# A change to a kernel

A Trainium2 kernel in Tile. Each change is traced through the code before it is run; then its result is given, and at the end why.

## The inputs

From the reference program:

~~~python
D_MODEL = 1024
BATCH = 1
SEQ = 1024
DEPTH = 1
CHUNK = 64
GMLP_BLOCK = 128
GMLP_GROUPS = 4
GMLP_WIDTH = D_MODEL
GMLP_GROUP_DIM = GMLP_WIDTH // GMLP_GROUPS
SB_HEADS = 16
SB_HEAD_DIM = 64
SB_WIDTH = SB_HEADS * SB_HEAD_DIM
SB_QBLOCK = 128
D_FF = 2816
N_BRANCHES = 2
D_IN = 2 * GMLP_WIDTH + 3 * SB_WIDTH + N_BRANCHES * D_MODEL
EPS = 1e-6
kernel_name = "hybrid_gmlp_stickbreaking_macaron_block"
_drawn_inputs = setup_inputs
def setup_inputs(seed: int = 0) -> dict:
    key = jax.random.key(seed)
    ks = jax.random.split(key, 24)
    f32 = jnp.float32
    def nrm(k, shape, fan_in):
        return jax.random.normal(k, shape, f32) * (fan_in ** -0.5)
    def gain(k, shape):
        return 1.0 + 0.05 * jax.random.normal(k, shape, f32)
    L = DEPTH
    return {
        "x": jax.random.normal(ks[0], (BATCH, SEQ, D_MODEL), f32),
        "ff1_norm": gain(ks[1], (L, D_MODEL)),
        "ff1_w_gate": nrm(ks[2], (L, D_MODEL, D_FF), D_MODEL),
        "ff1_w_up": nrm(ks[3], (L, D_MODEL, D_FF), D_MODEL),
        "ff1_w_down": nrm(ks[4], (L, D_FF, D_MODEL), D_FF),
        "mix_norm": gain(ks[5], (L, D_MODEL)),
        "w_in": nrm(ks[6], (L, D_MODEL, D_IN), D_MODEL),
        "b_gate": 0.05 * jax.random.normal(ks[7], (L, N_BRANCHES * D_MODEL), f32),
        "gmlp_ln_g": gain(ks[8], (L, GMLP_GROUPS, GMLP_GROUP_DIM)),
        "gmlp_ln_b": 0.05 * jax.random.normal(ks[9], (L, GMLP_GROUPS, GMLP_GROUP_DIM), f32),
        "gmlp_w_s": nrm(ks[10], (L, GMLP_GROUPS, GMLP_BLOCK, GMLP_BLOCK), GMLP_BLOCK),
        "gmlp_b_s": 1.0 + 0.1 * jax.random.normal(ks[11], (L, GMLP_GROUPS, GMLP_BLOCK), f32),
        "w_branch_a": nrm(ks[12], (L, GMLP_WIDTH, D_MODEL), GMLP_WIDTH),
        "w_branch_b": nrm(ks[13], (L, SB_WIDTH, D_MODEL), SB_WIDTH),
        "w_out": nrm(ks[14], (L, D_MODEL, D_MODEL), D_MODEL),
        "ff2_norm": gain(ks[15], (L, D_MODEL)),
        "ff2_w_gate": nrm(ks[16], (L, D_MODEL, D_FF), D_MODEL),
        "ff2_w_up": nrm(ks[17], (L, D_MODEL, D_FF), D_MODEL),
        "ff2_w_down": nrm(ks[18], (L, D_FF, D_MODEL), D_FF),
        "final_norm": gain(ks[19], (D_MODEL,)),
    }
def setup_inputs(seed=0):
    import zlib
    import numpy as np
    out = dict(_drawn_inputs(seed))
    spreads = {}
    factors = {'b_gate': 5.74, 'gmlp_ln_g': 4.546, 'gmlp_ln_b': 4.081, 'ff2_norm': 3.284}
    for name, (base, spread) in spreads.items():
        noise = np.random.default_rng([zlib.crc32(name.encode()), seed]).standard_normal(out[name].shape)
        drawn = base * np.exp(spread * noise) if base else spread * noise
        out[name] = __import__('jax').numpy.asarray(drawn.astype(out[name].dtype))
    for name, factor in factors.items():
        out[name] = (out[name] * factor).astype(out[name].dtype)
    return out
~~~

## The kernel

This version passes the check below. Parts that the changes do not touch are left out, as marked.

~~~python
from contextlib import ExitStack
import concourse.bass as bass
import concourse.tile as tile
from concourse import mybir
from concourse.masks import make_identity
F32 = mybir.dt.float32
F32R = mybir.dt.float32r
AF = mybir.ActivationFunctionType
ALU = mybir.AluOpType
PSUM = bass.MemoryType.PSUM
P = 128
S = 1024
D = 1024
DFF = 2816
NK = D // P
NT = S // P
HALF = 512
NHEAD = 16
HD = 64
EPS = 1e-6
XNB = 5
GAT = 4
KPB, BTB, WTB, DVB = 3, 6, 3, 4
FCH = 2
C_U, C_V, C_Q, C_K, C_VV, C_GA, C_GB = 0, 1024, 2048, 3072, 4096, 5120, 6144
class Kernel:
    def __init__(self, ctx, tc, a, out):
        self.tc, self.nc, self.a, self.out, self.ctx = tc, tc.nc, a, out, ctx
        pool = lambda name, bufs, **k: ctx.enter_context(tc.tile_pool(name=name, bufs=bufs, **k))
        self.dram = pool("dram", 1, space=bass.MemoryType.DRAM)
        self.const = pool("const", 1)
        self.hp = pool("hp", 4)
    def mixer_psum(self, tag, name):
        bufs = {"p0": 3, "p1": 2, "p2": 2, "p3": 1}[tag]
        return self.ps.tile([P, HALF], F32, tag=tag, bufs=bufs, name=name)
    def load_w(self, src, a, b, early=False):
        nc = self.nc
        raw = self.wp.tile([P, 1024], F32, tag="raw", bufs=2, name="raw")
        nc.sync.dma_start(out=raw.rearrange("p (a b) -> p a b", a=a), in_=src)
        wr = self.wp.tile([P, 2, 1024], F32R, tag="wr", bufs=3, name="wr")
        nc.scalar.copy(wr[:, 0, :], raw)
        (nc.gpsimd if early else nc.vector).tensor_tensor(wr[:, 1, :], raw, wr[:, 0, :].bitcast(F32), op=ALU.subtract)
        v = wr.rearrange("p t (a b) -> p t a b", a=a)
        return v[:, 0], v[:, 1]
    def load_cols(self, w, c0, kt0=0, nk=NK, n=P, early=False):
        src = w[kt0 * P:(kt0 + nk) * P, c0:c0 + n].rearrange("(k p) c -> p k c", p=P)
        return self.load_w(src, nk, n, early)
    def mm3(self, ps, lh, ll, rh, rl, first, last):
        mm = self.nc.tensor.matmul
        mm(ps, lhsT=lh, rhs=rh, start=first, stop=False)
        mm(ps, lhsT=lh, rhs=rl, start=False, stop=False)
        mm(ps, lhsT=ll, rhs=rh, start=False, stop=last)
    def split(self, hi, lo, src):
        self.nc.scalar.copy(hi, src)
        self.nc.vector.tensor_tensor(lo, src, hi.bitcast(F32), op=ALU.subtract)
    def proj_t(self, tag, wh, wl, half, rhs=None):
        ps = self.psum(tag, "pj")
        for k in range(NK):
            rh, rl = rhs(k, half) if rhs else (self.h[half][part][:, k, :] for part in range(2))
            self.mm3(ps, wh[:, k, :], wl[:, k, :], rh, rl, k == 0, k == NK - 1)
        return ps
    def proj_halves(self, *ws):
        ps = [self.psum("p0", "pj") for _ in ws]
        for q in range(2):
            qs = slice(q * 256, q * 256 + 256)
            for o, (wh, wl) in zip(ps, ws):
                for k in range(NK):
                    self.mm3(o[:, qs], wh[:, k, :], wl[:, k, :], *(self.h[0][part][:, k, qs] for part in range(2)), k == 0, k == NK - 1)
        return ps
    def utile(self, name, dt=F32, shape=(P, HALF)):
        return self.up.tile(list(shape), dt, tag="u", name=name)
    def gtile(self, name, dt=F32):
        return self.gp.tile([P, HALF], dt, tag="v", bufs=8, name=name)
    def rstd(self, x2):
        nc = self.nc
        ss = self.np_.tile([P, 2], F32, tag="ss", name="ss")
        sq = self.psum("p3", "sq")
        for i in range(2):
            nc.scalar.activation(sq, x2[i], AF.Square, accum_out=ss[:, i:i + 1])
        r = self.np_.tile([P, 2], F32, tag="rs", name="rs")
        nc.vector.tensor_scalar(r[:, 0:1], ss[:, 0:1], ss[:, 1:2], 1.0 / D, op0=ALU.add, op1=ALU.mult)
        nc.vector.tensor_scalar(r[:, 0:1], r[:, 0:1], EPS, None, op0=ALU.add)
        nc.gpsimd.tensor_tensor(r[:, 1:2], r[:, 0:1], self.neghalf, op=ALU.pow)
# ... lines 84 to 94 stand in the diff
    def gain(self, g):
        t = [self.utile("gain") for _ in range(2)]
        for i in range(2):
            self.nc.sync.dma_start(out=t[i], in_=g[i * HALF:(i + 1) * HALF].partition_broadcast(P))
# ... lines 99 to 111 stand in the diff
            self.split(o[0], o[1], ps.rearrange("p (k c) -> p k c", k=4))
    def form(self, pool, tag, bufs, src):
        f = pool.tile([P, 2, HALF], F32R, tag=tag, bufs=bufs, name=tag)
        self.split(f[:, 0, :], f[:, 1, :], src)
        return f
    def sums(self, tile, a11, a12, a21, a22):
        tt = self.nc.vector.tensor_tensor
        s1, s2, s3, s4 = (tile() for _ in range(4))
        tt(s1, a21, a22, op=ALU.add)
        tt(s2, s1, a11, op=ALU.subtract)
        tt(s3, a11, a21, op=ALU.subtract)
        tt(s4, a12, s2, op=ALU.subtract)
        return s1, s2, s3, s4
    def mm3f(self, ps, lh, ll, rh, rl, first, last):
        mm = self.nc.tensor.matmul
        mm(ps, lhsT=lh, rhs=rh, start=first, stop=False, skip_group_check=True)
# ... lines 128 to 140 stand in the diff
                nc.sync.dma_start(out=x, in_=xsrc[t * P:(t + 1) * P, :])
                return x
# ... lines 143 to 153 stand in the diff
                    for k in range(4):
# ... lines 155 to 234 stand in the diff
                        uhi, ulo = tile("act", 5), tile("act", 5)
                        tt(uhi, d, v, op=ALU.add)
# ... lines 237 to 343 stand in the diff
            half, c = t // 4, (t % 4) * P
            ps = self.psum(tags[t % 2], "pd")
            for k in range(FCH):
                ah, al = act[k, half]
                self.mm3(ps, ah[:, c:c + P], al[:, c:c + P], wds[i][0][:, k, :], wds[i][1][:, k, :], k == 0, k == FCH - 1)
            nc.vector.tensor_tensor(x[t][i], ps, x[t][i], op=ALU.add)
        if after is None:
            for i in range(2):
                for t in range(NT):
                    piece(t, i)
        else:
            for t in range(NT):
                for i in range(2):
                    piece(t, i)
                after(t)
    def attention(self, ap, ydram):
        nc, w_in = self.nc, self.a["w_in"][0]
        def proj_v(quad):
            units = [self.load_cols(w_in, C_VV + quad * 256, kt0, 4, 256) for kt0 in (0, 4)]
            vt = []
            for t in range(NT):
                half, c = t // 4, (t % 4) * P
                ps = self.psum("p1", "pv")
                for k in range(NK):
                    wh, wl = units[k // 4]
                    hh, hl = (self.h[half][part][:, k, c:c + P] for part in range(2))
                    self.mm3(ps[:, :256], hh, hl, wh[:, k % 4, :], wl[:, k % 4, :], k == 0, k == NK - 1)
                pool = ap if quad % 2 else self.gp
                v = pool.tile([P, 4, 2, HD], F32R, tag="v", bufs=8, name="v")
                self.split(v[:, :, 0, :], v[:, :, 1, :], ps[:, :256].rearrange("p (h d) -> p h d", h=4))
                vt.append(v)
            return vt
        def proj_qk(pair):
            lo, hi = slice(0, HD), slice(HD, P)
            kl = [ap.tile([P, S], F32R, tag="kl", bufs=3, name="kl") for _ in range(2)]
            q = [ap.tile([P, S], F32R, tag="q", bufs=3, name="q") for _ in range(2)]
            kh = [ap.tile([P, S], F32R, tag="kh", bufs=3, name="kh") for _ in range(2)]
            wh, wl = self.load_cols(w_in, C_Q + pair * P)
            for half in range(2):
                cs = slice(half * HALF, (half + 1) * HALF)
                ps = self.proj_t("p1", wh, wl, half)
                for e, (own, other) in enumerate(((lo, hi), (hi, lo))):
                    self.split(q[e][own, cs], q[e][other, cs], ps[own, :])
            wh, wl = self.load_cols(w_in, C_K + pair * P)
            for half in range(2):
                cs = slice(half * HALF, (half + 1) * HALF)
                ps = self.proj_t("p1", wh, wl, half)
                for e, (own, other) in enumerate(((lo, hi), (hi, lo))):
                    self.split(kh[e][own, cs], kl[e][own, cs], ps[own, :])
                    for k in (kh[e], kl[e]):
                        nc.sync.dma_start(out=k[other, cs].bitcast(F32), in_=k[own, cs].bitcast(F32))
            return [(q[e], kh[e], kl[e]) for e in range(2)]
        def head(hd, q, kh, kl, vt):
            hq, e = hd % 4, hd % 2
            own = slice(e * HD, e * HD + HD)
            other = slice(HD - e * HD, P - e * HD)
            for c in range(4):
                if c % 2 == 0:
                    av = self.psum("p3", "av")
                wts = []
                for b in (2 * c, 2 * c + 1):
                    kend = (b + 1) * P
                    kp = ap.tile([P, S], F32, tag="kp", bufs=KPB, name="kp")
                    bts = []
                    for s0 in range(0, kend, HALF):
                        n = min(HALF, kend - s0)
                        z = self.psum("p0", "z")
                        nc.tensor.matmul(z[:, :n], lhsT=q[:, b * P:(b + 1) * P], rhs=kh[:, s0:s0 + n], start=True, stop=False)
                        nc.tensor.matmul(z[:, :n], lhsT=q[:, b * P:(b + 1) * P], rhs=kl[:, s0:s0 + n], start=False, stop=True)
                        bt = ap.tile([P, HALF], F32, tag="bt", bufs=BTB, name="bt")
                        nc.scalar.activation(kp[:, s0:s0 + n], z[:, :n], AF.Sigmoid, scale=-(HD ** -0.5))
                        nc.scalar.activation(bt[:, :n], z[:, :n], AF.Sigmoid, scale=HD ** -0.5)
                        bts.append(bt)
                    dk = kp[:, b * P:kend]
                    db = bts[-1][:, (b % 4) * P:(b % 4 + 1) * P]
                    for d, fill in ((dk, 1.0), (db, 0.0)):
                        nc.gpsimd.affine_select(d, d, pattern=[[-1, P]], compare_op=ALU.is_gt, fill=fill, base=0, channel_multiplier=1)
                    rev = kp[:, 0:kend][:, ::-1]
                    nc.vector.tensor_tensor_scan(rev, rev, rev, 1.0, op0=ALU.mult, op1=ALU.bypass)
                    for i, bt in enumerate(bts):
                        n = min(HALF, kend - 1 - i * HALF)
                        eng = nc.vector if i == 1 and b >= DVB else nc.gpsimd
                        eng.tensor_tensor(bt[:, :n], bt[:, :n], kp[:, i * HALF + 1:i * HALF + 1 + n], op=ALU.mult)
                    wts.append(bts)
                ac = (c % 2) * 256
                for j0 in range(0, 2 * c + 2, 2):
                    diag = j0 == 2 * c
                    n = 384 if diag else 512
                    tr = self.psum("p2", "tr")
# ... lines 433 to 439 left out
                    wt = ap.tile([P, 2, HALF], F32R, tag="wt", bufs=WTB, name="wt")
                    self.split(wt[:, 0, :n], wt[:, 1, :n], tr[:, :n])
                    for jj in range(2):
                        lhs = vt[j0 + jj][:, hq].rearrange("p t d -> p (t d)")
                        o0 = P if diag and jj == 1 else 0
                        for part in range(2):
                            nc.tensor.matmul(
                                av[:, ac + o0:ac + 256], lhsT=lhs, rhs=wt[:, part, jj * 256:jj * 256 + 256 - o0],
                                start=j0 + jj + part == 0, stop=diag and jj == 1 and part == 1,
                            )
                if c % 2 == 1:
                    cs = slice((c // 2) * HALF, (c // 2 + 1) * HALF)
                    y = ap.tile([P, HALF], F32, tag="y", bufs=1, name="y")
                    nc.scalar.copy(y[own, :], av[other, :])
                    nc.vector.tensor_tensor(y[own, :], av[own, :], y[own, :], op=ALU.add)
                    nc.sync.dma_start(out=ydram[hd * HD:(hd + 1) * HD, cs], in_=y[own, :])
# ... lines 456 to 458 left out
        for pair in range(npair):
            for e in range(2):
                head(2 * pair + e, *qk[pair][e], vts[pair // 2])
            if pair % 2 == 1 and pair + 1 < npair:
                vts[pair // 2 + 1] = proj_v(pair // 2 + 1)
            if pair + 1 < npair:
                qk[pair + 1] = proj_qk(pair + 1)
    def gmlp(self, bs):
        nc, a, w_in = self.nc, self.a, self.a["w_in"][0]
        def uv_part(g):
# ... lines 469 to 473 left out
            for b in range(NT):
                if b == 4:
                    u_part(g, 0, ut)
                ps = self.psum("p1", "pv")
                half, c = b // 4, (b % 4) * P
                for k in range(NK):
                    wh, wl = units[k // 4]
                    hh, hl = (self.h[half][part][:, k, c:c + P] for part in range(2))
                    self.mm3(ps[:, :256], hh, hl, wh[:, k % 4, :], wl[:, k % 4, :], k == 0, k == NK - 1)
                vg = self.np_.tile([P, 256], F32, tag="xn", bufs=XNB, name="vg")
                nc.scalar.activation(vg, ps[:, :256], AF.Gelu)
                st = self.np_.tile([P, 6], F32, tag="st", bufs=2, name="st")
                nc.vector.bn_stats(st, vg)
                mv = self.np_.tile([P, 4], F32, tag="mv", bufs=2, name="mv")
                nc.vector.bn_aggr(mv[:, 0:2], st)
                nc.vector.tensor_scalar(mv[:, 2:3], mv[:, 1:2], EPS, None, op0=ALU.add)
                nc.gpsimd.tensor_tensor(mv[:, 3:4], mv[:, 2:3], self.neghalf, op=ALU.pow)
                nc.vector.tensor_scalar(vg, vg, mv[:, 0:1], mv[:, 3:4], op0=ALU.subtract, op1=ALU.mult)
                nc.vector.tensor_tensor(vg, vg, lg[:, 0, :], op=ALU.mult)
                nc.vector.tensor_tensor(vg, vg, lg[:, 1, :], op=ALU.add)
                v = self.utile("vl", F32R, (P, 2, 256))
                self.split(v[:, 0, :], v[:, 1, :], vg)
                vl.append(v)
            u_part(g, 1, ut)
            return vl, ut
        def u_part(g, i, ut):
            wh, wl = self.load_cols(w_in, C_U + g * 256 + i * P)
            for half in range(2):
                ps = self.proj_t("p0", wh, wl, half)
                ut[i, half] = self.utile("ut")
                nc.scalar.activation(ut[i, half], ps, AF.Gelu)
        def mixing(g):
            raw = self.np_.tile([P, P], F32, tag="xn", bufs=XNB, name="wsraw")
            nc.sync.dma_start(out=raw, in_=a["gmlp_w_s"][0, g])
            ps = self.psum("p2", "wst")
            nc.tensor.transpose(ps[:, :P], raw, self.ident)
            wt = self.utile("wm", F32R, (P, 2, P))
            self.split(wt[:, 0, :], wt[:, 1, :], ps[:, :P])
            nc.vector.memset(wt[64:P, :, 0:64].bitcast(F32), 0.0)
            return wt
        pa = {}
        for g in range(4):
            wm = mixing(g)
            vl, ut = uv_part(g)
            ya = {}
            for half in range(2):
                for i in range(2):
                    ps = self.psum("p2", "sm")
                    for b in range(4):
                        vh, vlo = (vl[half * 4 + b][:, part, i * P:(i + 1) * P] for part in range(2))
                        self.mm3(ps[:, b * P:(b + 1) * P], vh, vlo, wm[:, 0, :], wm[:, 1, :], True, True)
                    pv = ps.rearrange("p (b t) -> p b t", b=4)
                    nc.vector.tensor_tensor(pv, pv, bs[:, g:g + 1, :].broadcast_to([P, 4, P]), op=ALU.add)
                    nc.vector.tensor_tensor(ps, ps, ut[i, half], op=ALU.mult)
                    ya[i, half] = self.utile("yah", F32R), self.utile("yal", F32R)
                    self.split(*ya[i, half], ps)
            for c in range(2):
                wh, wl = self.load_cols(a["w_branch_a"][0], c * HALF, 2 * g, 2, HALF)
                for d in range(4 * c, 4 * c + 4):
                    ds = slice((d - 4 * c) * P, (d - 4 * c + 1) * P)
                    for half in range(2):
                        ps = self.psum("p0", "pa")
                        for i in range(2):
                            self.mm3(ps, wh[:, i, ds], wl[:, i, ds], *ya[i, half], i == 0, i == 1)
                        if g == 0:
                            pa[d, half] = self.utile("pa")
                            nc.vector.tensor_copy(pa[d, half], ps)
                        else:
                            nc.vector.tensor_tensor(pa[d, half], ps, pa[d, half], op=ALU.add)
        return pa
    def run(self):
        nc, tc, a, ctx = self.nc, self.tc, self.a, self.ctx
        self.ident = self.const.tile([P, P], F32, name="ident")
        make_identity(nc, self.ident)
        self.neghalf = self.const.tile([P, 1], F32, name="neghalf")
        nc.vector.memset(self.neghalf, -0.5)
        bgate = self.const.tile([P, 16], F32, name="bgate")
        xmid = self.dram.tile([S, D], F32, name="xmid")
        xres = self.dram.tile([S, D], F32, name="xres")
        ydram = self.dram.tile([D, S], F32, name="ydram")
# ... lines 554 to 563 stand in the diff
            pool = lambda name, bufs, **k: mixer.enter_context(tc.tile_pool(name=name, bufs=bufs, reuse_waits="tile", **k))
            self.wp, self.gp, self.ps = pool("wp", 3), pool("gp", 8), pool("ps", 2, space=PSUM)
# ... lines 566 to 574 stand in the diff
    def mixer(self, xmid, xres, ydram, bgate):
        nc, tc, a = self.nc, self.tc, self.a
        w_in = a["w_in"][0]
        nc.sync.dma_start(out=bgate, in_=a["b_gate"][0].rearrange("(c p) -> p c", p=P))
        with tc.tile_pool(name="attn", bufs=2, reuse_waits="tile") as ap:
            self.attention(ap, ydram)
        with tc.tile_pool(name="u2", bufs=42, reuse_waits="tile") as self.up, tc.tile_pool(name="np2", bufs=3, reuse_waits="tile") as self.np_:
            def gate(col, row, d, tag="p0", early=False):
                gh, gl = self.load_cols(w_in, col + d * P)
                out = []
                for half in range(2):
                    ps = self.proj_t(tag, gh, gl, half)
                    out.append(self.gtile("gate") if early else self.utile("gate"))
                    nc.scalar.activation(out[half], ps, AF.Sigmoid, bias=bgate[:, row + d:row + d + 1])
                return out
            ga = {d: gate(C_GA, 0, d, "p1", True) for d in range(GAT)}
            bs = self.utile("bs", F32, (P, 4, P))
            nc.sync.dma_start(out=bs.rearrange("p g t -> p (g t)"), in_=a["gmlp_b_s"][0].rearrange("g t -> (g t)").partition_broadcast(P))
            ma = self.gmlp(bs)
            for d in range(NK):
                g = ga.pop(d) if d in ga else gate(C_GA, 0, d, "p1", True)
                for half in range(2):
                    nc.vector.tensor_tensor(ma[d, half], ma[d, half], g[half], op=ALU.mult)
            gb = {}
            yb = [[], None]
            def load_y(k, half, hi, lo):
                raw = self.np_.tile([P, HALF], F32, tag="xn", bufs=XNB, name="yraw")
                nc.sync.dma_start(out=raw, in_=ydram[k * P:(k + 1) * P, half * HALF:(half + 1) * HALF])
                self.split(hi, lo, raw)
            for d in range(NK):
                gb[d, 0], gb[d, 1] = gate(C_GB, NK, d, "p0", d < NK // 2)
                yb[0].append((self.utile("ybh", F32R), self.utile("ybl", F32R)))
                load_y(d, 0, *yb[0][d])
            yb[1] = [self.hp.tile([P, NK, HALF], F32R, tag="h", name=f"yb{part}") for part in range(2)]
            for k in range(NK):
                load_y(k, 1, *(yb[1][part][:, k, :] for part in range(2)))
            yrhs = lambda k, half: yb[0][k] if half == 0 else (yb[1][part][:, k, :] for part in range(2))
            m = {}
            for d in range(NK):
                wh, wl = self.load_cols(a["w_branch_b"][0], d * P)
                for half in range(2):
                    ps = self.proj_t("p0", wh, wl, half, yrhs)
                    nc.vector.tensor_tensor(ps, ps, gb[d, half], op=ALU.mult)
                    nc.vector.tensor_tensor(ps, ps, ma[d, half], op=ALU.add)
                    mh, ml = self.utile("mh", F32R), (self.gtile if d < NK // 2 else self.utile)("ml", F32R)
                    self.split(mh, ml, ps)
                    m[d, half] = mh, ml
            x = [[None, None] for _ in range(NT)]
            for t in range(NT):
                for i in range(2):
                    x[t][i] = self.utile("x")
                    nc.sync.dma_start(out=x[t][i], in_=xmid[t * P:(t + 1) * P, i * HALF:(i + 1) * HALF])
            def after2(t):
                for i in range(2):
                    nc.sync.dma_start(out=xres[t * P:(t + 1) * P, i * HALF:(i + 1) * HALF], in_=x[t][i])
            for c0 in range(0, NK, FCH):
                wds = []
                for i in range(2):
                    wds.append(self.load_cols(a["w_out"][0], i * HALF, c0, FCH, HALF))
                act = {(k, half): m[c0 + k, half] for k in range(FCH) for half in range(2)}
                self.down(x, act, wds, after2 if c0 + FCH == NK else None, ("p1", "p1") if c0 + FCH == NK else ("p0", "p1"))
_INS = [
    "x", "ff1_norm", "ff1_w_gate", "ff1_w_up", "ff1_w_down", "mix_norm", "w_in", "b_gate", "gmlp_ln_g", "gmlp_ln_b",
    "gmlp_w_s", "gmlp_b_s", "w_branch_a", "w_branch_b", "w_out", "ff2_norm", "ff2_w_gate", "ff2_w_up", "ff2_w_down",
    "final_norm",
]
def kernel(**inputs):
    import numpy as np
    import concourse.bacc as bacc
    from concourse.bass_utils import run_bass_kernel_spmd
    nc = bacc.Bacc("TRN2", target_bir_lowering=False, num_devices=1)
    arrays, args = {}, {}
    for name in _INS:
        v = np.ascontiguousarray(inputs[name])
        arrays[f"in_{name}_dram"] = v
        args[name] = nc.dram_tensor(f"in_{name}_dram", v.shape, mybir.dt.from_np(v.dtype), kind="ExternalInput").ap()
    out = nc.dram_tensor("out_dram", (1, S, D), F32, kind="ExternalOutput").ap()
    with tile.TileContext(nc, schedule_with_timeline_sim=True) as tc, ExitStack() as ctx:
# ... lines 653 to 655 left out
~~~

## The check

Each version is built for the chip and then run in the instruction-level simulator with its race detector on. The run must end, and the outputs must be finite and agree with the reference within bounds. A version can fail by a data race, a semaphore race, a deadlock, NaN or inf, wrong values, a read of memory that it has not written, or a refusal by the build. The simulator fills memory that was never written with NaN and refuses most reads of bytes that still belong to an earlier tile. Tile gives a tile its slot at its first write; tiles of one tag take their slots in the order in which the code first writes them, while other ready work may be reordered; a deadlock over slots is found when the kernel is built. The race detector takes semaphore waits and drains, with what follows from them, as order. Queue order serves between TensorE's matmuls and transposes, except in the row-tile case below; on another engine it does not order a compute instruction's write after an earlier compute instruction's read, whatever the distance. It also counts as data races, when nothing orders them, two engines on one PSUM bank and 32-partition quadrant, reads included; two matmuls from different row tiles of one tiling mode into one bank and quadrant; and two Pool instructions in which different Q7 cores both read or both write the same 16 partitions, the cores being counted from each operand's start partition. A wait on an engine's compute instruction covers its earlier compute instructions. Most reads of SBUF or PSUM bytes last written under another tensor's name are refused, padding included.

## Change 1, to the kernel above

~~~diff
--- before.py
+++ after.py
@@ -84,11 +84,12 @@
         return r[:, 1:2]
     def normed(self, x, gain, tiles, offload):
         nc = self.nc
-        if offload:
-            nc.gpsimd.tensor_tensor(tiles[1], x[1], gain[1], op=ALU.mult)
+        far = [i for i in range(2) if i >= 2 - offload]
+        for i in far:
+            nc.gpsimd.tensor_tensor(tiles[i], x[i], gain[i], op=ALU.mult)
         r = self.rstd(x)
         for i in range(2):
-            if offload and i == 1:
+            if i in far:
                 nc.scalar.activation(tiles[i], tiles[i], AF.Copy, scale=r)
             else:
                 nc.vector.scalar_tensor_tensor(tiles[i], x[i], r, gain[i], op0=ALU.mult, op1=ALU.mult)
@@ -99,13 +100,13 @@
         return t
     def new_h(self):
         return [[self.hp.tile([P, NK, HALF], F32R, tag="h", name=f"h{half}{part}") for part in range(2)] for half in range(2)]
-    def norm_t(self, x, t, gain, h, split=True):
+    def norm_t(self, x, t, gain, h, offload=1):
         nc = self.nc
         half, c = t // 4, (t % 4) * P
         xns = [self.np_.tile([P, HALF], F32, tag="xn", bufs=XNB, name="xn") for _ in range(2)]
-        self.normed(x[t], gain, xns, split)
+        self.normed(x[t], gain, xns, offload)
         for i, xn in enumerate(xns):
-            ps = self.psum("p2" if split else ("p2", "p1")[i], "nt")
+            ps = self.psum("p2", "nt")
             for k in range(4):
                 nc.tensor.transpose(ps[:, k * P:(k + 1) * P], xn[:, k * P:(k + 1) * P], self.ident)
             o = [h[half][part][:, i * 4:i * 4 + 4, c:c + P] for part in range(2)]
@@ -128,13 +129,12 @@
         mm(ps, lhsT=lh, rhs=rl, start=False, stop=False, skip_group_check=True)
         mm(ps, lhsT=ll, rhs=rh, start=False, stop=last, skip_group_check=True)
     def right_forms(self, xsrc, gain_src, tp):
-        nc, tt = self.nc, self.nc.vector.tensor_tensor
+        nc, tt, pt = self.nc, self.nc.vector.tensor_tensor, self.nc.gpsimd.tensor_tensor
         names = ("B11", "B21", "T2", "T1", "T3", "T4", "B22")
         T = {n: (self.hp if i < 4 else tp).tile([P, 4, 2, HALF], F32R, tag="h", name=n) for i, n in enumerate(names)}
         with self.tc.tile_pool(name="pre", bufs=1, reuse_waits="tile") as pre:
             tmp = lambda tag, bufs: pre.tile([P, HALF], F32, tag=tag, bufs=bufs, name=tag)
             self.np_ = pre
-            xs = []
             gain = pre.tile([P, D], F32, tag="gain", name="gain")
             def load(t):
                 x = pre.tile([P, D], F32, tag="xr", bufs=2, name="xr")
@@ -143,11 +143,12 @@
             keep = {}
             nxt = load(0)
             nc.sync.dma_start(out=gain, in_=gain_src.partition_broadcast(P))
+            cut = lambda y: [y[:, i * HALF:(i + 1) * HALF] for i in range(2)]
+            r3 = lambda y: y.rearrange("p (k c) -> p k c", k=4)
             for t in range(NT):
                 x, nxt = nxt, load(t + 1) if t + 1 < NT else None
-                xn = [tmp("xn", 3) for _ in range(2)]
-                cut = lambda y: [y[:, i * HALF:(i + 1) * HALF] for i in range(2)]
-                self.normed(cut(x), cut(gain), xn, t >= 4)
+                xn = [tmp("xn", 4) for _ in range(2)]
+                self.normed(cut(x), cut(gain), xn, 0)
                 n = []
                 for i in range(2):
                     ps = self.psum("ps", "nt")
@@ -155,80 +156,83 @@
                         nc.tensor.transpose(ps[:, k * P:(k + 1) * P], xn[i][:, k * P:(k + 1) * P], self.ident)
                     n.append(ps)
                 c = (t % 4) * P
-                r3 = lambda y: y.rearrange("p (k c) -> p k c", k=4)
-                def put(name, src):
-                    o = T[name]
-                    self.split(o[:, :, 0, c:c + P], o[:, :, 1, c:c + P], r3(src))
+                def put(name, src, sub):
+                    hi, lo = T[name][:, :, 0, c:c + P], T[name][:, :, 1, c:c + P]
+                    nc.scalar.copy(hi, r3(src))
+                    sub(lo, r3(src), hi.bitcast(F32), op=ALU.subtract)
+                    return hi.bitcast(F32), lo.bitcast(F32)
                 if t < 4:
                     for i, name in enumerate(("B11", "B21")):
-                        put(name, n[i])
+                        hi, lo = put(name, n[i], tt)
                         keep[i, t] = tmp("keep", 8)
-                        nc.scalar.copy(keep[i, t], n[i])
+                        pt(r3(keep[i, t]), hi, lo, op=ALU.add)
                 else:
-                    t1, t2, t3, t4 = (tmp("t", 3) for _ in range(4))
+                    t1, t2, t3, t4 = (tmp("t", 4) for _ in range(4))
                     b12 = tmp("b12", 1)
                     tt(t1, n[0], keep[0, t - 4], op=ALU.subtract)
                     nc.scalar.copy(b12, n[0])
-                    put("T1", t1)
                     tt(t2, n[1], t1, op=ALU.subtract)
-                    put("T2", t2)
+                    put("T2", t2, tt)
+                    put("T1", t1, pt)
                     tt(t3, n[1], b12, op=ALU.subtract)
-                    put("T3", t3)
-                    put("B22", n[1])
+                    put("T3", t3, pt)
+                    put("B22", n[1], tt)
                     tt(t4, t2, keep[1, t - 4], op=ALU.subtract)
-                    put("T4", t4)
+                    put("T4", t4, pt)
         return T
     def ffn(self, xsrc, gain_src, wg, wu, wd, before, after):
         nc, tc, tt = self.nc, self.tc, self.nc.vector.tensor_tensor
-        nff, nj = DFF // P, DFF // P // 2
-        aform = {n: self.dram.tile([nj * P, HALF], F32, name=f"{self.stage}_{n}") for n in ("A11", "A12", "A22", "S1", "S2", "S3", "S4")}
-        t2dram = self.dram.tile([nj * P, HALF], F32, name=f"{self.stage}_t2")
+        nff, nj, nhead = DFF // P, DFF // P // 2, 4
+        scratch = {n: self.dram.tile([nj * P, D], F32, name=f"{self.stage}_{n}") for n in ("a11a12", "s2s1", "s3s4", "a22t4", "t2t1", "t3")}
+        def dst(n, j, i=None):
+            cs = slice(0, D) if i is None else slice(i * HALF, (i + 1) * HALF)
+            return scratch[n][j * P:(j + 1) * P, cs]
+        cut = lambda y: [y[:, i * HALF:(i + 1) * HALF] for i in range(2)]
         with ExitStack() as outer:
             fps = outer.enter_context(tc.tile_pool(name="fps", bufs=8, space=PSUM, reuse_waits="tile"))
             self.psum = lambda tag, name: fps.tile([P, HALF], F32, tag="ps", name=name)
             bp = outer.enter_context(tc.tile_pool(name="bp", bufs=1, reuse_waits="tile"))
+            rawt = lambda: bp.tile([P, D], F32, tag="raw", bufs=4, name="raw")
             with tc.tile_pool(name="tp", bufs=3, reuse_waits="tile") as tp:
                 T = self.right_forms(xsrc, gain_src, tp)
                 with tc.tile_pool(name="pa", bufs=1, reuse_waits="tile") as pa:
                     tile = lambda tag, bufs: pa.tile([P, HALF], F32, tag=tag, bufs=bufs, name=tag)
-                    def weights(f):
-                        raw = []
-                        for w in (wg, wu):
-                            r = bp.tile([P, D], F32, tag="raw", bufs=4, name="raw")
-                            nc.sync.dma_start(out=r.rearrange("p (k c) -> p k c", k=NK), in_=w[:, f * P:(f + 1) * P].rearrange("(k p) c -> p k c", p=P))
-                            raw += [r[:, :HALF], r[:, HALF:]]
-                        return raw
+                    def weights(w, f):
+                        r = rawt()
+                        nc.sync.dma_start(out=r.rearrange("p (k c) -> p k c", k=NK), in_=w[:, f * P:(f + 1) * P].rearrange("(k p) c -> p k c", p=P))
+                        return cut(r)
                     def product(ps, src, right, first, last=True):
                         f = self.form(bp, "wf", 8, src)
                         for k in range(4):
                             ks = slice(k * P, (k + 1) * P)
                             self.mm3f(ps, f[:, 0, ks], f[:, 1, ks], T[right][:, k, 0, :], T[right][:, k, 1, :], first and k == 0, last and k == 3)
                     def head(f):
-                        raw = weights(f)
+                        gate = weights(wg, f)
                         b, a = self.psum("ps", "pb"), self.psum("ps", "pa")
-                        product(b, raw[0], "B11", True)
-                        p1 = tile("pe", 4)
+                        product(b, gate[0], "B11", True)
+                        p1 = tile("pe", 3)
                         nc.scalar.copy(p1, b)
-                        product(a, raw[1], "B21", True)
-                        glo = tile("gs", 4)
+                        product(a, gate[1], "B21", True)
+                        glo = tile("gs", 6)
                         tt(glo, a, p1, op=ALU.add)
-                        return raw, b, glo
+                        return gate, b, glo
                     def gated(g, u):
-                        s = tile("gs", 4)
+                        s = tile("gs", 6)
                         nc.scalar.activation(s, g, AF.Sigmoid)
                         nc.vector.scalar_tensor_tensor(s, g, 0.5, s, op0=ALU.mult, op1=ALU.mult)
                         tt(u, u, s, op=ALU.mult)
                         return u
-                    def tail(f, raw, b, glo):
-                        a11, a12, a21, a22 = raw
-                        s1, s2, s3, s4 = self.sums(lambda: tile("ws", 4), *raw)
+                    def tail(f, gate, b, glo):
+                        a11, a12 = weights(wg, f) if f < nhead else gate
+                        a21, a22 = weights(wu, f)
+                        s1, s2, s3, s4 = self.sums(lambda: tile("ws", 3), a11, a12, a21, a22)
                         product(b, s2, "T2", False)
-                        w = tile("pe", 4)
+                        w = tile("pe", 3)
                         nc.scalar.copy(w, b)
                         d = self.psum("ps", "pd")
                         product(d, s1, "T1", True)
                         product(b, s3, "T3", False)
-                        v = tile("pe", 4)
+                        v = tile("pe", 3)
                         nc.scalar.copy(v, b)
                         e = self.psum("ps", "pe")
                         product(e, a22, "T4", True)
@@ -237,107 +241,99 @@
                         product(d, s4, "B22", False)
                         tt(ulo, v, e, op=ALU.subtract)
                         lo = gated(glo, ulo)
-                        ghi = tile("gs", 4)
+                        ghi = tile("gs", 6)
                         tt(ghi, d, w, op=ALU.add)
                         return lo, gated(ghi, uhi)
-                    heads = {f: head(f) for f in range(2)}
+                    def pairs():
+                        return [pa.tile([P, D], F32, tag="as", bufs=3, name="as") for _ in range(2)]
+                    def left_sums(j, a11, a12, a21, a22):
+                        s21, s34 = pairs()
+                        self.sums(iter((s21[:, HALF:], s21[:, :HALF], s34[:, :HALF], s34[:, HALF:])).__next__, a11, a12, a21, a22)
+                        for n, i, y in (("a11a12", 0, a11), ("a11a12", 1, a12), ("a22t4", 0, a22), ("s2s1", None, s21), ("s3s4", None, s34)):
+                            nc.sync.dma_start(out=dst(n, j, i), in_=y)
+                    def right_sums(j):
+                        r = [rawt() for _ in range(2)]
+                        for i in range(2):
+                            nc.sync.dma_start(out=r[i], in_=wd[(2 * j + i) * P:(2 * j + i + 1) * P, :])
+                        (b11, b12), (b21, b22) = cut(r[0]), cut(r[1])
+                        t21, t34 = pairs()
+                        (t2, t1), (t3, t4) = cut(t21), cut(t34)
+                        tt(t1, b12, b11, op=ALU.subtract)
+                        tt(t2, b22, t1, op=ALU.subtract)
+                        tt(t3, b22, b12, op=ALU.subtract)
+                        tt(t4, t2, b21, op=ALU.subtract)
+                        for n, i, y in (("t2t1", None, t21), ("t3", 0, t3), ("a22t4", 1, t4)):
+                            nc.sync.dma_start(out=dst(n, j, i), in_=y)
+                    heads = {f: head(f) for f in range(nhead)}
                     for f in range(nff):
-                        out = tail(f, *heads.pop(f))
+                        out = tail(f, *(heads.pop(f) if f in heads else head(f)))
                         if f % 2 == 0:
                             even = out
+                            right_sums(f // 2)
                         else:
-                            j = f // 2
-                            blocks = dict(zip(("A11", "A12", "A21", "A22"), (even[0], out[0], even[1], out[1])))
-                            blocks |= zip(("S1", "S2", "S3", "S4"), self.sums(lambda: tile("as", 3), *blocks.values()))
-                            for n, dst in aform.items():
-                                nc.sync.dma_start(out=dst[j * P:(j + 1) * P, :], in_=blocks[n])
-                        if f + 2 < nff:
-                            heads[f + 2] = head(f + 2)
+                            left_sums(f // 2, even[0], out[0], even[1], out[1])
             with tc.tile_pool(name="pb", bufs=1, reuse_waits="tile") as pb:
                 self.np_ = pb
                 x = [pb.tile([P, D], F32, tag="x", bufs=NT, name="x") for _ in range(NT)]
                 xh = lambda t, i: x[t][:, i * HALF:(i + 1) * HALF]
-                cut = lambda y: [y[:, i * HALF:(i + 1) * HALF] for i in range(2)]
-                wdq = lambda j, r, c: wd[(2 * j + r) * P:(2 * j + r + 1) * P, c * HALF:(c + 1) * HALF]
-                af = lambda n, j: aform[n][j * P:(j + 1) * P, :]
-                def pair(*srcs):
-                    r = bp.tile([P, D], F32, tag="raw", bufs=4, name="raw")
-                    for i, src in enumerate(srcs):
-                        nc.sync.dma_start(out=r[:, i * HALF:(i + 1) * HALF], in_=src)
+                def pair(src):
+                    r = rawt() if len(src) == 1 else pb.tile([P, D], F32, tag="rw", bufs=3, name="rw")
+                    for i, y in enumerate(src):
+                        o = r if len(src) == 1 else r[:, i * HALF:(i + 1) * HALF]
+                        nc.sync.dma_start(out=o if len(y.shape) == 2 else o.rearrange("p (r c) -> p r c", r=2), in_=y)
                     return cut(r)
-                def one(src):
-                    r = pb.tile([P, HALF], F32, tag="rw", bufs=3, name="rw")
-                    nc.sync.dma_start(out=r, in_=src)
-                    return r
                 def pform(j, src):
                     return self.form(bp, "wf", 8, src) if j % 2 == 0 else self.form(pb, "pf", 8, src)
                 def step(fl, fr, bank, t, first, last):
                     ts = slice(t * P, (t + 1) * P)
                     self.mm3f(bank, fl[:, 0, ts], fl[:, 1, ts], fr[:, 0, :], fr[:, 1, :], first, last)
                 banks = lambda: [self.psum("ps", "pd") for _ in range(4)]
-                wt = lambda: pb.tile([P, HALF], F32, tag="wt", bufs=3, name="wt")
+                def two(left, right, A, B, fresh):
+                    for j in range(nj):
+                        (la, lb), (ra, rb) = pair(left(j)), pair(right(j))
+                        fs = [pform(j, y) for y in (la, ra, lb, rb)]
+                        for t in range(4):
+                            step(fs[0], fs[1], A[t], t, j == 0 and "A" in fresh, j == nj - 1)
+                            step(fs[2], fs[3], B[t], t, j == 0 and "B" in fresh, j == nj - 1)
                 A, B = banks(), banks()
-                for j in range(nj):
-                    la, lb = pair(af("A11", j), af("A12", j))
-                    ra, rb = pair(wdq(j, 0, 0), wdq(j, 1, 0))
-                    fs = [pform(j, y) for y in (la, ra, lb, rb)]
-                    for t in range(4):
-                        step(fs[0], fs[1], A[t], t, j == 0, j == nj - 1)
-                        step(fs[2], fs[3], B[t], t, j == 0, j == nj - 1)
+                col1 = lambda j: wd[2 * j * P:(2 * j + 2) * P, :HALF].rearrange("(r p) c -> p r c", r=2)
+                two(lambda j: [dst("a11a12", j)], lambda j: [col1(j)], A, B, "AB")
                 for t in range(NT):
                     nc.sync.dma_start(out=x[t], in_=xsrc[t * P:(t + 1) * P, :])
                 for t in range(4):
                     tt(xh(t, 0), A[t], xh(t, 0), op=ALU.add)
                     tt(xh(t, 0), B[t], xh(t, 0), op=ALU.add)
                 B = banks()
-                for j in range(nj):
-                    la, lb = pair(af("S2", j), af("S1", j))
-                    b11, b12 = pair(wdq(j, 0, 0), wdq(j, 0, 1))
-                    b22 = one(wdq(j, 1, 1))
-                    t1, t2 = wt(), wt()
-                    tt(t1, b12, b11, op=ALU.subtract)
-                    tt(t2, b22, t1, op=ALU.subtract)
-                    nc.sync.dma_start(out=t2dram[j * P:(j + 1) * P, :], in_=t2)
-                    fs = [pform(j, y) for y in (la, t2, lb, t1)]
-                    for t in range(4):
-                        step(fs[0], fs[1], A[t], t, False, j == nj - 1)
-                        step(fs[2], fs[3], B[t], t, j == 0, j == nj - 1)
+                two(lambda j: [dst("s2s1", j)], lambda j: [dst("t2t1", j)], A, B, "B")
                 for t in range(4):
                     tt(xh(t, 1), A[t], xh(t, 1), op=ALU.add)
                     tt(xh(t + 4, 1), B[t], xh(t + 4, 1), op=ALU.add)
-                for j in range(nj):
-                    la, lb = pair(af("S3", j), af("S4", j))
-                    b12, b22 = pair(wdq(j, 0, 1), wdq(j, 1, 1))
-                    t3 = wt()
-                    tt(t3, b22, b12, op=ALU.subtract)
-                    fs = [pform(j, y) for y in (la, t3, lb, b22)]
-                    for t in range(4):
-                        step(fs[0], fs[1], A[t], t, False, j == nj - 1)
-                        step(fs[2], fs[3], B[t], t, False, j == nj - 1)
+                b22 = lambda j: wd[(2 * j + 1) * P:(2 * j + 2) * P, HALF:]
+                two(lambda j: [dst("s3s4", j)], lambda j: [dst("t3", j, 0), b22(j)], A, B, "")
                 gain = pb.tile([P, D], F32, tag="gain", name="gain")
                 nc.sync.dma_start(out=gain, in_=before.partition_broadcast(P))
                 for t in range(4):
                     tt(xh(t, 1), B[t], xh(t, 1), op=ALU.add)
-                    tt(xh(t + 4, 0), A[t], xh(t + 4, 0), op=ALU.add)
-                    tt(xh(t + 4, 1), A[t], xh(t + 4, 1), op=ALU.add)
-                    after(t, cut(x[t]), cut(gain))
-                A = banks()
-                late = 5
-                fs = {}
-                for j in range(nj):
-                    la, t2 = pair(af("A22", j), t2dram[j * P:(j + 1) * P, :])
-                    b21 = one(wdq(j, 1, 0))
-                    t4 = wt()
-                    tt(t4, t2, b21, op=ALU.subtract)
-                    fs[j] = [pform(j, y) for y in (la, t4)]
-                    if j < nj - late:
-                        for t in range(4):
-                            step(*fs[j], A[t], t, j == 0, False)
+                old, A, fs = A, banks(), {}
+                def last(js, ts, load=True):
+                    for j in js:
+                        if load:
+                            fs[j] = [pform(j, y) for y in pair([dst("a22t4", j)])]
+                        for t in ts:
+                            step(*fs[j], A[t], t, j == 0, j == nj - 1)
+                last(range(3), range(4))
                 for t in range(4):
-                    for j in range(nj - late, nj):
-                        step(*fs[j], A[t], t, False, j == nj - 1)
+                    tt(xh(t + 4, 0), old[t], xh(t + 4, 0), op=ALU.add)
+                    tt(xh(t + 4, 1), old[t], xh(t + 4, 1), op=ALU.add)
+                after(0, cut(x[0]), cut(gain), 2)
+                after(1, cut(x[1]), cut(gain), 2)
+                last(range(3, 6), range(4))
+                after(2, cut(x[2]), cut(gain), 2)
+                after(3, cut(x[3]), cut(gain), 2)
+                for t in range(4):
+                    last(range(6, nj), [t], t == 0)
                     tt(xh(t + 4, 0), xh(t + 4, 0), A[t], op=ALU.subtract)
-                    after(t + 4, cut(x[t + 4]), cut(gain))
+                    after(t + 4, cut(x[t + 4]), cut(gain), 1)
     def down(self, x, act, wds, after=None, tags=("p0", "p1")):
         nc = self.nc
         def piece(t, i):
@@ -554,10 +550,10 @@
         w_in = a["w_in"][0]
         self.stage = "f1"
         hm = self.new_h()
-        def after(t, x, gain):
+        def after(t, x, gain, offload):
             for i in range(2):
                 nc.sync.dma_start(out=xmid[t * P:(t + 1) * P, i * HALF:(i + 1) * HALF], in_=x[i])
-            self.norm_t({t: x}, t, gain, hm)
+            self.norm_t({t: x}, t, gain, hm, offload)
         self.ffn(a["x"][0], a["ff1_norm"][0], a["ff1_w_gate"][0], a["ff1_w_up"][0], a["ff1_w_down"][0], a["mix_norm"][0], after)
         self.h = hm
         with ExitStack() as mixer:
@@ -566,9 +562,9 @@
             self.psum = self.mixer_psum
             self.mixer(xmid, xres, ydram, bgate)
         self.stage = "f2"
-        def after3(t, x, gain):
+        def after3(t, x, gain, offload):
             xo = [self.np_.tile([P, HALF], F32, tag="xn", bufs=XNB, name="xo") for _ in range(2)]
-            self.normed(x, gain, xo, True)
+            self.normed(x, gain, xo, offload)
             for i in range(2):
                 nc.sync.dma_start(out=self.out[0, t * P:(t + 1) * P, i * HALF:(i + 1) * HALF], in_=xo[i])
         self.ffn(xres, a["ff2_norm"][0], a["ff2_w_gate"][0], a["ff2_w_up"][0], a["ff2_w_down"][0], a["final_norm"], after3)
~~~

### Trace

1. Hunks in order.
 - `normed`: bool `offload` becomes a count; `far` lists the halves done by GpSimd plus ScalarE.
 - `norm_t`: takes `offload`; the tag is always "p2".
 - `right_forms`: `xn` 3→4 and `t` 3→4 slots; `put` takes its subtract engine; `keep` is now hi+lo on GpSimd; T2 is put before T1.
 - `ffn` first phase: six scratch DRAM tensors [1408, 1024]; four heads ahead; `pe` 4→3, `gs` 4→6, `ws` 4→3; `as` is 3 tiles of [P, D]; `left_sums` and `right_sums` store pairs.
 - `ffn` second phase: `pair`, `two` and `last` replace the open loops; `rw` is [P, D]; `wt` and `t2dram` go; `after` calls move between `last` pieces.
 - `run`: both `after` callbacks take `offload`.

2. `far = [i for i in range(2) if i >= 2 - offload]`: offload 0 gives [], 1 gives [1], 2 gives [0, 1]. With 2, GpSimd writes both tiles from `x` and `gain`, all SBUF, then `AF.Copy, scale=r` finishes them. With 0, `scalar_tensor_tensor` writes both. Every half is written. The callbacks match: `after(0, cut(x[0]), cut(gain), 2)` against `after(t, x, gain, offload)`.

3. Does a Pool instruction touch PSUM in `put`? The `pt` calls are `put("T1", t1, pt)`, `put("T3", t3, pt)` and `put("T4", t4, pt)`, whose sources are SBUF temporaries. `put("B22", n[1], tt)`, `put("T2", t2, tt)` and the B11/B21 puts use VectorE, with at most one PSUM input each. `pt(r3(keep[i, t]), hi, lo, op=ALU.add)` reads SBUF only. The Trainium skill (PSUM) bars GpSimd from PSUM; no call breaks it. All these operands start at partition 0, so each Q7 core keeps its own partitions. A Pool F32R write of this form is also written in `load_w` under `early`, though no call sets it.

4. Is `keep` accurate? hi is the rounded value and lo the rounded remainder, so hi+lo differs from n by no more than the rounding of lo. The formulas stay t1 = B12−B11, t2 = B22−t1, t3 = B22−B12, t4 = t2−B21. First writes into `hp` are B11, B21, T2, T1 (4 slots); into `tp` T3, B22, T4 (3 slots). At t = 4 the four `t` tiles fit four slots.

5. PSUM in the first phase, 8 banks. Heads 0..3 each keep `b` (4 banks), and `a` frees after `glo`. Tail 0 adds `d` and `e`: 6. From f = 4 the head runs just before its tail: `heads.pop(f) if f in heads else head(f)`. No shortage.

6. `gs` has 6: glo0..3 take four, `s` in `gated(glo, ulo)` the fifth, `ghi` the sixth; the next `s` takes what glo0 or the first `s` freed. Must a slot be taken in rotation, so that tail 1's `s` would need glo1's? The earlier version wrote glo2 in head(2) before tail 1 read glo1, with 4 slots: glo0, glo1, s, ghi, s, glo2; rotation would have given glo2 the live glo1's slot. Allocation is from a free pool, so this closes. `pe` with 3: p1 dies at `tt(glo, a, p1...)`; w and v live together, 2 of 3.

7. `ws` with 3 slots for s1..s4: does s4 wait for ever? `tt(s4, a12, s2)` needs a slot. s2 cannot be free before s4 reads it. s1 has its last read in `product(d, s1, "T1", True)`, through `form`: a ScalarE copy and a VectorE subtract into a `wf` tile. That form comes later in code than s4's write, but needs only s1 and a `wf` slot. `wf` tiles go in order s2, s1, s3, a22, s4; the s2 form reads s2, already written, and its matmuls need only T2 and `b`. So the s1 form can go first, s1's slot frees, and s4 follows. It needs VectorE work to pass the blocked subtract, which is allowed: other ready work may be reordered. s3's form gives a second way out. No cycle.

8. `raw` has 4 [P, D]. Tail f < 4 reloads the gate weights, `weights(wg, f) if f < nhead else gate`, and loads wu: two live; `right_sums` takes two more. Each frees after its reads. `cut` gives k-tiles 0..3 and 4..7, as the former raw[:, :HALF] and raw[:, HALF:] did. `act` 5: the even pair and odd pair hold 4; f = 2's `uhi` takes the fifth and its `ulo` waits for `left_sums` and its stores, which need nothing from f = 2.

9. `left_sums`: the iterator hands out s1→s21[:, HALF:], s2→s21[:, :HALF], s3→s34 left, s4→s34 right; the generator takes exactly four. "s2s1" therefore holds [S2|S1] and "s3s4" [S3|S4]. `right_sums`: `(t2, t1) = cut(t21)`, `(t3, t4) = cut(t34)`, with r[0] row block 2j and r[1] row block 2j+1, giving b11, b12, b21, b22. "a22t4" gets A22 at i = 0 and T4 at i = 1. f = 0, 2, …, 20 covers j = 0..10, f = 1, …, 21 the same; every row is written. "t3" is written and read only in its left half. `as` 3: two live tiles plus one free, each freed by its stores, which wait for nothing later.

10. Space, first phase per partition. hp 65536, tp 49152, raw 16384, wf 32768: 163840. `pa`: pe 6144, gs 12288, ws 6144, act 10240, as 12288: 47104. Sum 210944. `pre`: gain 4096, xr 8192, xn 8192, keep 16384, t 8192, b12 2048, also 47104, plus ss and rs, 64 if padded to 32 bytes. Constants 512+32+64 = 608. The peak is 211616 against about 208 KiB = 212992. The unchanged mixer holds hp 65536, wp 32768, gp 16384, u2 86016, xn 10240, st and mv 128, constants 608: 211680, and it builds. Second phase: hp 65536, bp 49152, x 32768, rw 12288, pf 32768, gain 4096, xn 10240: 206848. All fit.

11. Second phase products. `two` on j = 0: a11a12 with `col1` gives A11·B11 into A and A12·B21 into B; `o.rearrange("p (r c) -> p r c", r=2)` matches the [128, 2, 512] source. Then S2·T2 continues A ("B" fresh only) and S1·T1 starts B. Then S3·T3 into A and S4·B22 into B with no start; `rw` has both halves filled by two DMAs. Each pairing equals the removed loops. Scratch reads carry Tile's DRAM dependencies, as the former `aform` tiles' did, and each name is unique by stage.

12. Banks at the end: `old, A, fs = A, banks(), {}` evaluates the right side first. old (4) and B (4) fill PSUM; the `tt(xh(t, 1), B[t]...)` loop frees B before the new A is written at j = 0. `sq` and `nt` come after old is read, using its 4 banks. No operation freeing old or B depends on the new A.

13. `last`: j in 0..2, then 3..5, then 6..10. Start is only at j = 0, stop only at 10. In the final piece, forms 6..10 live across four t: wf holds 6, 8, 10 (6 of 8), pf holds 7, 9 (4 of 8). Loads happen only at t = 0. x[0..3] are complete before `after(0..3)`, since both A and both B shares were added; x[t+4] gets old into both halves, then minus A, before `after(t + 4, ..., 1)`.

14. Weighing: no fault found in values, space, banks or operands. The riskiest change is `ws` at three slots, closed by `product(d, s1, "T1", True)`, whose form needs no s4 and frees s1. The space slack is small but matched by the mixer. The forecast is a pass.

Verdict before the run: it passes the check (chance of passing: 83 in 100).

### Result

The version passed the check. It also gave the right result on a Trainium2 chip.

## Why change 1 passed

A near version deadlocked:

~~~text
DeadlockException: Deadlock detected!
Tile gs_662 (needed by I-663, InstActivation from kernel.py::221) is waiting for a slot of tag 'gs' (without tag= or offset=, a tile's tag is its name) of pool 'pa' (bufs=4); all of that tag's slots are held by gs_449, gs_487, gs_525, gs_563.
Tile pe_863 (needed by I-864, InstTensorCopy from kernel.py::236) is waiting for a slot of tag 'pe' (without tag= or offset=, a tile's tag is its name) of pool 'pa' (bufs=3); all of that tag's slots are held by pe_592, pe_712, pe_830.
[cut]
~~~

From that version to this one:

~~~diff
--- before.py
+++ after.py
@@ -214,9 +214,9 @@
                         nc.scalar.copy(p1, b)
                         product(a, gate[1], "B21", True)
-                        glo = tile("gs", 4)
+                        glo = tile("gs", 6)
                         tt(glo, a, p1, op=ALU.add)
                         return gate, b, glo
                     def gated(g, u):
-                        s = tile("gs", 4)
+                        s = tile("gs", 6)
                         nc.scalar.activation(s, g, AF.Sigmoid)
                         nc.vector.scalar_tensor_tensor(s, g, 0.5, s, op0=ALU.mult, op1=ALU.mult)
@@ -226,5 +226,5 @@
                         a11, a12 = weights(wg, f) if f < nhead else gate
                         a21, a22 = weights(wu, f)
-                        s1, s2, s3, s4 = self.sums(lambda: tile("ws", 4), a11, a12, a21, a22)
+                        s1, s2, s3, s4 = self.sums(lambda: tile("ws", 3), a11, a12, a21, a22)
                         product(b, s2, "T2", False)
                         w = tile("pe", 3)
@@ -242,5 +242,5 @@
                         tt(ulo, v, e, op=ALU.subtract)
                         lo = gated(glo, ulo)
-                        ghi = tile("gs", 4)
+                        ghi = tile("gs", 6)
                         tt(ghi, d, w, op=ALU.add)
                         return lo, gated(ghi, uhi)
~~~

The place most likely to break is `gs` during the run-ahead. `heads = {f: head(f) for f in range(nhead)}` with `nhead` 4 writes four `glo` tiles before any tail. Each `glo` is last read in its own tail's `gated(glo, ulo)`, which first needs a further `gs` tile for `s`. `s = tile("gs", 6)` and its two companions keep it right: `glo` takes four slots, `s` the fifth, `ghi` the sixth. `lo = gated(glo, ulo)` then frees `s` and the first `glo`.

The near version had 4 slots. Its message has `gs_662`, needed by an `InstActivation`, waiting while `gs_449`, `gs_487`, `gs_525` and `gs_563` hold all four. Counted from the diff's hunk headers, line 221 is `nc.scalar.activation(s, g, AF.Sigmoid)`, so `gs_662` is an `s`. In code order the first four `gs` tiles are the four `glo`, and none of them can be freed before the first `s` is written, so they are the four holders. The `pe` line looks secondary: `w` is held until `tt(ghi, d, w, op=ALU.add)`, and `ghi` is written behind `s`, so the three held `pe` tiles are likely `w` tiles of successive tails.

The cut of `ws` to 3 pays for the slots: 6 `gs` with 4 `ws` would make 213600 bytes against about 208 KiB (not run). The deciding rule, a slot held until its tile's last access (for these `gs` tiles a read), comes from the message and the order of the code.

The trace in hindsight. The forecast was right. Step 6 decided it: four `glo`, `s` fifth, `ghi` sixth, which is the count the near version failed. Its free-pool reading agrees with the message, which speaks of all slots being held. The byte sums of step 10 recount to 211616, 211680 and 206848. The pass settles the doubts of steps 7 and 8 over `ws` at 3, `act` at 5 and `raw` at 4. Step 14 named `ws` as the riskiest change; the near run, which had `ws` at 4, puts the weight on `gs`.

To carry over. When a change starts more loop iterations ahead, count for each tag the tiles held until the delayed consumer, and add those the consumer must first write under the same tag before it frees any; then recheck the space total.
